# A change to a kernel

A Trainium2 kernel in Tile. Each change is traced through the code before it is run; then its result is given, and at the end why.

## The inputs

From the reference program:

~~~python
D_MODEL = 2048
BATCH = 1
SEQ = 256
DEPTH = 2
GRID_W = 64
CTX_LEN = 256
N_MIXERS = 3
EXPAND = 2
D_BRANCH = EXPAND * D_MODEL
FNET_GROUPS = 16
FNET_GROUP_DIM = D_BRANCH // FNET_GROUPS
ATTN_HEAD_DIM = 64
ATTN_Q_HEADS = D_BRANCH // ATTN_HEAD_DIM
ATTN_KV_HEADS = 8
ATTN_GROUP = ATTN_Q_HEADS // ATTN_KV_HEADS
WINDOW = 128
ATTN_BLOCK = 128
ROPE_BASE = 10000.0
GMLP_CHUNK = 128
GMLP_GROUPS = 16
GMLP_GROUP_DIM = D_BRANCH // GMLP_GROUPS
EPS = 1e-6
NEG_INF = -1e30
kernel_name = 'hybrid_fnet_swa_gmlp_prefix_dit'
_drawn_inputs = setup_inputs
def setup_inputs(seed: int = 0) -> dict:
    key = jax.random.key(seed)
    ks = jax.random.split(key, 18)
    n_of = [len(range(m, DEPTH, N_MIXERS)) for m in range(N_MIXERS)]
    kvw2 = 2 * ATTN_KV_HEADS * ATTN_HEAD_DIM
    def nrm(k, shape, s):
        return jax.random.normal(k, shape, jnp.float32) * s
    return {
        'x': nrm(ks[0], (BATCH, SEQ, D_MODEL), 1.0),
        'c': nrm(ks[1], (BATCH, D_MODEL), 1.0),
        'ctx': nrm(ks[2], (BATCH, CTX_LEN, D_MODEL), 1.0),
        'c_ctx': nrm(ks[3], (D_MODEL,), 1.0),
        'norm_g': 1.0 + nrm(ks[4], (DEPTH, D_MODEL), 0.02),
        'ada_w': nrm(ks[5], (DEPTH, D_MODEL, 3 * D_MODEL), 0.5 * D_MODEL ** -0.5),
        'ada_b': nrm(ks[6], (DEPTH, 3 * D_MODEL), 0.02),
        'w_out': nrm(ks[7], (DEPTH, D_BRANCH, D_MODEL), D_BRANCH ** -0.5),
        'fnet_w_in': nrm(ks[8], (n_of[0], D_MODEL, 2 * D_BRANCH), D_MODEL ** -0.5),
        'fnet_w_mix': nrm(ks[9], (n_of[0], FNET_GROUPS, FNET_GROUP_DIM, FNET_GROUP_DIM), FNET_GROUP_DIM ** -0.5),
        'attn_w_in': nrm(ks[10], (n_of[1], D_MODEL, 2 * D_BRANCH + kvw2), D_MODEL ** -0.5),
        'attn_sink': nrm(ks[11], (n_of[1], ATTN_Q_HEADS), 0.5),
        'gmlp_w_in': nrm(ks[12], (n_of[2], D_MODEL, 3 * D_BRANCH), D_MODEL ** -0.5),
        'gmlp_w_s': nrm(ks[13], (n_of[2], GMLP_GROUPS, GMLP_CHUNK, GMLP_CHUNK), GMLP_CHUNK ** -0.5),
        'gmlp_b_s': 1.0 + nrm(ks[14], (n_of[2], GMLP_GROUPS, GMLP_CHUNK), 0.02),
        'gmlp_ln_g': 1.0 + nrm(ks[15], (n_of[2], D_BRANCH), 0.02),
        'gmlp_ln_b': nrm(ks[16], (n_of[2], D_BRANCH), 0.02),
        'final_g': 1.0 + nrm(ks[17], (D_MODEL,), 0.02),
    }
def setup_inputs(seed=0):
    import zlib
    import numpy as np
    out = dict(_drawn_inputs(seed))
    spreads = {}
    factors = {'ctx': 4.084, 'norm_g': 8.0, 'ada_b': 4.499, 'attn_sink': 8.0, 'final_g': 2.823}
    for name, (base, spread) in spreads.items():
        noise = np.random.default_rng([zlib.crc32(name.encode()), seed]).standard_normal(out[name].shape)
        drawn = base * np.exp(spread * noise) if base else spread * noise
        out[name] = __import__('jax').numpy.asarray(drawn.astype(out[name].dtype))
    for name, factor in factors.items():
        out[name] = (out[name] * factor).astype(out[name].dtype)
    return out
~~~

## The kernel

This version passes the check below. Parts that the changes do not touch are left out, as marked.

~~~python
from contextlib import ExitStack, nullcontext
import numpy as np
import concourse.bass as bass
import concourse.tile as tile
from concourse import mybir
from concourse._compat import with_exitstack
from concourse.masks import make_identity
F32 = mybir.dt.float32
F32R = mybir.dt.float32r
AF = mybir.ActivationFunctionType
ALU = mybir.AluOpType
AX = mybir.AxisListType
P = 128
D = 2048
KT = D // P
DB = 4096
NB = DB // P
N = 256
G = 16
GD = 256
NE = 6
EPS = 1e-6
@with_exitstack
def tile_dit(ctx: ExitStack, tc: tile.TileContext, a: dict, out: bass.AP):
    nc = tc.nc
    V, S, PE, GP = nc.vector, nc.scalar, nc.tensor, nc.gpsimd
    const = ctx.enter_context(tc.tile_pool(name="const", bufs=1))
    rawp = ctx.enter_context(tc.tile_pool(name="raw", bufs=3))
    wsp = ctx.enter_context(tc.tile_pool(name="ws", bufs=6))
    actp = ctx.enter_context(tc.tile_pool(name="act", bufs=20))
    pp = ctx.enter_context(tc.tile_pool(name="ps", bufs=8, space=bass.MemoryType.PSUM))
    dram = ctx.enter_context(tc.tile_pool(name="dram", bufs=1, space=bass.MemoryType.DRAM))
    def psum():
        return pp.tile([P, 512], F32, tag="ps", name="ps")
    def raw(src, q=None):
        t = rawp.tile([P, D], F32, tag="raw", name="raw")
        n = src.shape[-1]
        last_dma[0] = (q or nc.sync).dma_start(t[:, :n], src).ins
        return t
    last_dma = [None]
    def act(dt=F32):
        return actp.tile([P, 512], dt, tag="act", name="act")
    def cload(name, shape, q=None, pool=const):
        t = pool.tile(shape, F32, tag=name, name=name)
        (q or nc.gpsimd).dma_start(t, a[name])
        return t
    def split(h, l, src):
        S.copy(h, src)
        V.tensor_tensor(l, src, h.bitcast(F32), op=ALU.subtract)
    def ws(name, dt=F32):
        return wsp.tile([P, 1024], dt, tag="ws", name=name)
    def half_split(t, i):
        h, l = ws("wh", F32R), ws("wl", F32R)
        cast[0] = S.copy(h, t[:, i * 1024 : (i + 1) * 1024]).ins
        V.tensor_tensor(l, t[:, i * 1024 : (i + 1) * 1024], h.bitcast(F32), op=ALU.subtract)
        return h, l
    cast = [None]
    def ws_split(t):
        return [half_split(t, i) for i in range(2)]
    def mm3(o, wh, wl, xh, xl, start, stop):
        PE.matmul(o, wh, xh, start=start, stop=False)
        PE.matmul(o, wh, xl, start=False, stop=False)
        return PE.matmul(o, wl, xh, start=False, stop=stop).ins
    epsd = const.tile([P, 1], F32, name="epsd")
    GP.memset(epsd, EPS)
    def root(r, v, t, src, bias=None, between=lambda: None):
        first = S.activation(t, src, AF.Sqrt, bias=epsd if bias is None else bias, scale=1.0 / D).ins
        vi = V.tensor_scalar(v, src, 1.0 / D, EPS if bias is None else bias, op0=ALU.mult, op1=ALU.add).ins
        with tc.issue_after(vi):
            between()
        V.reciprocal(r, t)
        V.tensor_tensor(t, r, r, op=ALU.mult)
        V.scalar_tensor_tensor(t, t, -0.5, v, op0=ALU.mult, op1=ALU.mult)
        return first, V.scalar_tensor_tensor(r, t, 1.5, r, op0=ALU.add, op1=ALU.mult).ins
    ident = const.tile([P, P], F32, name="ident")
    make_identity(nc, ident)
    ones = const.tile([P, 1], F32, name="ones")
    GP.memset(ones, 1.0)
    mhalf = const.tile([P, 4], F32, name="mhalf")
    GP.memset(mhalf, -0.5)
    def bcast_rows(r4, dst):
        o = psum()
        for t in range(4):
            PE.matmul(o[:, t * P : (t + 1) * P], r4[:, t : t + 1].broadcast_to([P, P]), ident, start=True, stop=True)
        S.copy(dst, o)
    gs0 = const.tile([P, KT, 2], F32, name="gs0")
    sh0 = const.tile([P, KT, 2], F32, name="sh0")
    gt0 = const.tile([P, KT, 2], F32, name="gt0")
    gs1 = const.tile([P, KT, 2], F32, name="gs1")
    sh1 = const.tile([P, KT, 2], F32, name="sh1")
    gt1 = const.tile([P, KT, 1], F32, name="gt1")
# ... lines 92 to 95 left out
    root_set = const.tile([P, 1], F32, name="root_set")
    S.activation(root_set, epsd, AF.Sqrt)
    sel = const.tile([P, 2], F32, name="sel")
    V.tensor_reduce(sel, ident.rearrange("p (c s) -> p s c", s=32)[:, 0:2, :], axis=AX.X, op=ALU.add)
    def load_uh(g, kh, ld=raw):
        v = ld(a["wu"][g, kh])[:, : 8 * 2 * 127].rearrange("p (k s c) -> p k s c", k=8, s=2)
        m = wsp.tile([P, 8, 127], F32, tag="ws", name="wm")
        V.tensor_tensor(m, v[:, :, 0, :], v[:, :, 1, :], op=ALU.subtract)
        V.tensor_tensor(v[:, :, 0, :], v[:, :, 0, :], v[:, :, 1, :], op=ALU.add)
        return v[:, :, 0, :], m
    def wf(name, dt=F32):
        return wfp.tile([P, 1024], dt, tag="wf", name=name)
    def split_uh(v, m, nms=("m", "p")):
        fl = {}
        for nm, t in [(nm, {"m": m, "p": v}[nm]) for nm in nms]:
            l, h = (wf(f"w{nm}{x}", F32R)[:, : 8 * 127].rearrange("p (k c) -> p k c", k=8) for x in "lh")
            split(h, l, t)
            fl[nm] = (h, l)
        return fl
    def raw_u(src):
        ucnt[0] += 1
        if ucnt[0] % 4:
            return raw(src)
        t = rawu.tile([P, D], F32, tag="rawu", name="rawu")
        nc.sync.dma_start(t[:, : src.shape[-1]], src)
        return t
    ucnt = [0]
    def load_u(g):
        return [split_uh(*f) for f in [load_uh(g, kh, raw_u) for kh in range(2)]]
    lay0 = ctx.enter_context(ExitStack())
    adap = lay0.enter_context(tc.tile_pool(name="ada", bufs=1))
    hxp = lay0.enter_context(tc.tile_pool(name="hx", bufs=14))
    c32 = adap.tile([P, KT, 32], F32, name="c32")
# ... lines 129 to 131 left out
    def hxt(dt=F32):
        return hxp.tile([P, 512], dt, tag="hx", name="hx")
    def h_tile(k):
        return hxt(F32R) if k in outer else act(F32R)
    r_bc = adap.tile([P, 512], F32, name="r_bc")
# ... lines 137 to 140 left out
    sx = sta.enter_context(tc.tile_pool(name="sx", reuse_waits="tile", bufs=1))
    zd = [dram.tile([P, 512], F32, name=f"zd{b}") for b in range(NE)]
    wu0 = []
    with tc.tile_pool(name="st", reuse_waits="tile", bufs=1, side="right") as st, ExitStack() as sts:
        dm = sx.tile([P, 2, N], F32, name="dm")
        ss = st.tile([P, 4, 4], F32, name="ss")
        rr = st.tile([P, 4], F32, name="rr")
        f0 = st.tile([P, KT, 2], F32, name="f0")
        sh16 = st.tile([P, KT, 2], F32, name="sh16")
# ... lines 150 to 152 left out
        def raw_st(src):
            n = ring[0] % ring[1]
            ring[0] += 1
            if n < 3:
                t = rawp.tile([P, D], F32, tag="raw", name="raw")
            elif n < 5:
                t = st.tile([P, D], F32, tag="raw2", name="raw2", bufs=2)
            else:
                t = r3[0].tile([P, D], F32, tag="raw3", name="raw3")
            load(t[:, : src.shape[-1]], src)
            return t
        def load(dst, src):
            with tc.issue_after(last_dma[0]) if last_dma[0] else nullcontext():
                last_dma[0] = nc.sync.dma_start(dst, src).ins
        extp = []
        def ext(dt=F32):
            return extp[0].tile([P, 512], dt, tag="ext", name="ext")
# ... lines 170 to 174 left out
        def ada_load(n):
            i, which, kg = strips[n]
            adat[n] = raw_st(a["awp"][which, i, kg])
        for t in range(4):
            xn.append(sx.tile([P, D], F32, tag="xn", name="xn", bufs=4))
# ... lines 180 to 186 left out
        def pinned():
            return tc.issue_after(pe_end[0]) if pe_end[0] else nullcontext()
        def square(t, n=2, b=0):
            w = 2048 // n
            for c, f in enumerate((S, V)):
                dump = wsp.tile([P, 1024], F32, tag="ws", name="dump")[:, 0:w]
                x = xn[t][:, (b + c) * w : (b + c + 1) * w]
                o = ss[:, t, b + c : b + c + 1]
                if f is S:
                    S.activation(dump, x, AF.Square, accum_out=o)
                else:
                    V.tensor_tensor_reduce(dump, x, x, 1.0, 0.0, ALU.mult, ALU.add, o)
        def norm(s, between=lambda: None, under=lambda: None):
            q = slice(2 * s, 2 * s + 2)
            s2 = st.tile([P, 2], F32, name=f"s2{s}")
            with tc.issue_after(rend[0]) if s else nullcontext():
                V.tensor_reduce(s2, ss[:, q, 0 : 2 if s else 4], axis=AX.X, op=ALU.add)
            v, r, t = (st.tile([P, 2], F32, name=f"r{n}{s}") for n in "vrt")
            chain = root(r, v, t, s2, None, between)[1]
            dh = sx.tile([P, 2, N], F32R, name=f"dh{s}")
            dl = sx.tile([P, 2, N], F32R, name=f"dl{s}")
# ... lines 208 to 217 left out
        def xsplit(t, c):
            h, l = (sx.tile([P, 512], F32R, tag=f"xs{j}", name=f"xs{j}", bufs=4) for j in range(2))
            split(h, l, xn[t][:, c * 512 : (c + 1) * 512])
            xs[t, c] = (h, l)
        def dft(s, c):
            xv = [xs.pop((2 * s + tt, c)) for tt in range(2)]
            dh, dl = dd[s]
            for kp in (2 * c, 2 * c + 1):
                o = psum()
                for kk in range(2):
                    for tt in range(2):
                        q = slice((kp % 2) * N + kk * P, (kp % 2) * N + (kk + 1) * P)
                        pe_end[0] = mm3(o[:, kk * N : (kk + 1) * N], xv[tt][0][:, q], xv[tt][1][:, q], dh[:, tt, :], dl[:, tt, :], tt == 0, tt == 1)
                rawx[kp][s] = act()
                S.copy(rawx[kp][s], o)
        xT = [[None, None] for _ in range(8)]
        def turn_x(s, kps):
            o = {kp: psum() for kp in kps}
            for tt in range(2):
                for kp in kps:
                    for kk in range(2):
                        pe_end[0] = PE.transpose(o[kp][:, kk * N + tt * P : kk * N + (tt + 1) * P], xn[2 * s + tt][:, (2 * kp + kk) * P : (2 * kp + kk + 1) * P], ident).ins
            return o
        def copy_x(s, kp, o):
            xT[kp][s] = hxt() if kp < 4 else act()
            if kp % 2:
                S.copy(xT[kp][s], o)
            else:
                V.tensor_copy(xT[kp][s], o)
        def x_load(kp):
            t = xT[kp][1] = hxt()
            load(t.rearrange("p (k n) -> p k n", k=2), a["xT"][:, 2 * kp : 2 * kp + 2, N : 2 * N])
# ... lines 250 to 264 left out
        def rows_of(which):
            r = st.tile([P, 512], F32, tag="rows", name="rows")
            S.copy(r, oa.pop(which))
            return r
        def turn():
# ... lines 270 to 276 left out
            mod = st.tile([P, 4, 2], F32, tag="mod", name="mod")
# ... lines 278 to 284 left out
        def z_load(i):
            if i:
                t = [wf("wr"), wf("wr"), (ws if i == 2 else wf)("wr")]
            else:
                t = [sx.tile([P, D], F32, tag="xn", name="xn", bufs=4) for _ in range(2)]
                t = [t[0][:, 0:1024], t[0][:, 1024:2048], t[1][:, 0:1024]]
            for j in range(2):
                load(t[j], a["wz0"][i, :, j * 1024 : (j + 1) * 1024])
            load(t[2].rearrange("p (b c) -> p b c", b=NE - 4), a["wz"][0 : NE - 4, :, i * 512 : (i + 1) * 512].rearrange("b p c -> p b c"))
            return t
        def z_split(i, t):
            h, l = ((wf if i % 2 else ws)(n, F32R) for n in ("wh", "wl"))
            split(h, l, t)
            return h, l
        def z_w(i, t, half):
            p = z_split(i, t[half])
            if half == 0:
                q = z_split(i, t[2])
                zb[i] = [tuple(x[:, b * 512 : (b + 1) * 512] for x in q) for b in range(NE - 4)]
            for j in (2 * half, 2 * half + 1):
                zw[4 * i + j] = [
                    *(tuple(t[:, (j % 2) * 512 + b * P : (j % 2) * 512 + (b + 1) * P] for t in p) for b in range(4)),
                    *(tuple(t[:, j * P : (j + 1) * P] for t in q) for q in zb[i]),
                ]
# ... lines 309 to 311 left out
        def z_x(k):
            h, l = (ext(F32R), ext(F32R)) if k else (hxt(F32R), hxt(F32R))
            for s in range(2):
                q = slice(s * N, (s + 1) * N)
                t = xT[k // 2][s][:, (k % 2) * N : (k % 2 + 1) * N]
                V.scalar_tensor_tensor(t, t, gs0[:, k, s : s + 1], r_bc[:, q], op0=ALU.mult, op1=ALU.mult)
                S.activation(h[:, q], t, AF.Identity, bias=sh0[:, k, s : s + 1])
                z_l[k] = V.scalar_tensor_tensor(l[:, q], t, sh0[:, k, s : s + 1], h[:, q].bitcast(F32), op0=ALU.add, op1=ALU.subtract).ins
            zx[k] = (h, l)
        def z_step(k, bs=range(NE)):
            if not zo:
                zo.extend(psum() for _ in range(NE))
            with pinned():
                for b in bs:
                    pe_end[0] = mm3(zo[b], *zw[k][b], *zx[k], k == 0, k == KT - 1)
            if NE - 1 in bs:
                zx.pop(k)
# ... lines 329 to 408 left out
        wfp = us.enter_context(tc.tile_pool(name="wfp", reuse_waits="tile", bufs=8))
        extp.append(sts.enter_context(tc.tile_pool(name="extp", reuse_waits="tile", bufs=10, side="right")))
        r3.append(sts.enter_context(tc.tile_pool(name="raw3", reuse_waits="tile", bufs=1, side="right")))
        ub = us.enter_context(tc.tile_pool(name="ub", reuse_waits="tile", bufs=1))
        ch = ub.tile([P, 4, P], F32R, name="ch")
        cl = ub.tile([P, 4, P], F32R, name="cl")
        ring[:] = 0, 6
        for i in range(4):
            for j in range(4):
# ... lines 418 to 436 left out
                if i == 2 and j == 2:
                    cst = wsp.tile([P, 4, P], F32, tag="ws", name="cst")
# ... lines 439 to 450 left out
    uc = us.enter_context(tc.tile_pool(name="uc", reuse_waits="tile", bufs=2, side="right"))
    mk = cload("mk", [96, G], pool=adap)
    wsr = wsp.tile([P, 512], F32, tag="ws", name="wsr")
# ... lines 454 to 459 left out
    ua = us.enter_context(tc.tile_pool(name="ua", reuse_waits="tile", bufs=2))
    def load_m(g):
        m = uc.tile([P, 2, GD], F32, tag="m", name="m", bufs=1) if g else wsp.tile([P, 2, GD], F32, tag="ws", name="m")
        (nc.scalar if g else nc.gpsimd).dma_start(m, a["wm"][g])
        mt = wsp.tile([P, 2, GD], F32, tag="ws", name="mt")
        lr = uc.tile([P, 2, GD], F32R, tag="ml", name="ml")
        mh = uc.tile([P, 2, GD], F32R, tag="mh", name="mh")
# ... lines 467 to 477 left out
        pqh = ua.tile([P, 512], F32R, tag="pqh", name="pqh")
        pql = ua.tile([P, 512], F32R, tag="pql", name="pql")
        split(pqh, pql, o)
        sp = ua.tile([96, GD], F32R, tag="sp", name="sp")
# ... lines 482 to 485 left out
    fd = [dram.tile([P, 512], F32, name=f"fd{b}") for b in range(NB)]
    rawu = us.enter_context(tc.tile_pool(name="rawu", reuse_waits="tile", bufs=1))
    up = us.enter_context(tc.tile_pool(name="up", reuse_waits="tile", bufs=2))
    asp = up.tile([96, 2, 130], F32R, name="asp", bufs=1)
    for g in range(G):
        w = load_u(g) if g else wu0
        if g == 0:
            am = []
            for i in range(2):
                mh = up.tile([P, 2, P], F32R, name=f"mh{i}", bufs=1)
                ml = up.tile([P, 2, P], F32R, name=f"ml{i}", bufs=1)
# ... lines 497 to 503 left out
        def part(xs, ks=range(KT)):
            for nm, c0, c1 in xs:
                if nm not in oa:
                    oa[nm] = psum()[0:127, 0 : 2 * (c1 - c0)].rearrange("p (s j) -> p s j", s=2)
            for k in ks:
                for nm, c0, c1 in xs:
                    wh, wl = w[k // 8][nm]
                    h, l = hx[k]
                    mm3(oa[nm], wh[:, k % 8, :], wl[:, k % 8, :], h[:, :, c0:c1], l[:, :, c0:c1], k == 0, k == KT - 1)
# ... lines 513 to 517 left out
        if g == 0:
# ... lines 519 to 522 left out
            osl = up.tile([32, 2, 130], F32, name="osl", bufs=1)
            S.copy(osl, o2[32:64])
            osp = up.tile([32, 2, 130], F32, name="osp", bufs=1)
# ... lines 526 to 537 left out
        ph = up.tile([127, 2, 130], F32R, tag="aph", name="aph")
        pl = up.tile([127, 2, 130], F32R, tag="apl", name="apl")
        split(ph, pl, oa["p"])
        def mix(g=g, mh=mh, ml=ml, ph=ph, pl=pl, pqh=pqh, pql=pql, sp=sp):
            for db in range(2):
# ... lines 543 to 551 left out
                gsb = up.tile([P, 2, P], F32, tag="gsb", name="gsb")
                S.copy(gsb, gv)
                ft = up.tile([P, 2, N], F32, tag="ft", name="ft")
# ... lines 555 to 561 left out
    def ada_done(i):
        layer, which, dst = ((0, 2, gt0), (1, 1, gs1), (1, 0, sh1), (1, 2, gt1))[i]
        ns = dst.shape[-1]
        V.tensor_tensor(dst, acc[:, i, 0, :, 0:ns], acc[:, i, 1, :, 0:ns], op=ALU.add)
        V.tensor_tensor(dst, dst, adab[:, layer, which, :, 0:ns], op=ALU.add)
        if (layer, which) == (1, 1):
            V.scalar_tensor_tensor(dst, dst, 1.0, ng[:, 1], op0=ALU.add, op1=ALU.mult)
    def ada_jobs():
        for pieces in ((0,), (1, 2, 3)):
            for kh in range(2):
                cb = adat.tile([P, 2, 1024], F32, tag="cb", name="cb")
# ... lines 573 to 589 left out
    adat = lay0.enter_context(tc.tile_pool(name="adat", bufs=1))
    junk = adat.tile([P, 1024], F32, name="junk")
    acc = adat.tile([P, 4, 2, KT, 2], F32, name="acc")
    with tc.tile_pool(name="yp", reuse_waits="tile", bufs=32) as ypool:
        ys = []
        for b in range(NB):
            y = ypool.tile([P, 512], F32, tag="y", name="y")
# ... lines 597 to 599 left out
        def make_hs(k):
            xt = act()
            hs_end[2] = nc.gpsimd.dma_start(xt, a["xT"][:, k, :]).ins
            h, l = h_tile(k), h_tile(k)
            for s in range(2):
                q = slice(s * N, (s + 1) * N)
                t = xt[:, q]
                V.scalar_tensor_tensor(t, t, gs0[:, k, s : s + 1], r_bc[:, q], op0=ALU.mult, op1=ALU.mult)
                hs_end[1] = S.activation(h[:, q], t, AF.Identity, bias=sh0[:, k, s : s + 1]).ins
                hs_end[0] = V.scalar_tensor_tensor(l[:, q], t, sh0[:, k, s : s + 1], h[:, q].bitcast(F32), op0=ALU.add, op1=ALU.subtract).ins
            hs.append((h, l))
        with tc.tile_pool(name="zp", reuse_waits="tile", bufs=2) as zp:
            def z_out(b, o):
                y = ys[b]
                z = zp.tile([P, 512], F32, tag="z", name="z")
                S.activation(z, o, AF.Silu)
                V.tensor_tensor(y, y, z, op=ALU.mult)
                if b >= NE + 4:
                    with tc.issue_after(hs_end[0]) if b < NE + 8 else nullcontext():
                        for _ in range(2 if b % 4 == 2 else 1):
                            next(ada)
            o4 = [psum() for _ in range(4)]
            for kg in range(4):
                wr = rawp.tile([P, D], F32, tag="raw", name="raw")
# ... lines 624 to 641 left out
            for b in range(NE):
                z = zp.tile([P, 512], F32, tag="z", name="z")
# ... lines 644 to 658 left out
        def y_split0(i):
            for j in range(2):
                h, l = hxt(F32R), hxt(F32R)
                split(h, l, ys[i % 16 * 2 + j])
                yy[i, j] = (h, l)
# ... lines 664 to 686 left out
        for i in range(32):
# ... lines 688 to 700 left out
            if i == 31:
                kv_raw = raw(a["wkv"][0])
                kv_h = wsp.tile([P, 1024], F32R, tag="ws", name="wh")
                kv_l = wsp.tile([P, 1024], F32R, tag="ws", name="wl")
# ... lines 705 to 713 left out
    x1d = dram.tile([2, P, D], F32, name="x1d")
    gated = dram.tile([1, D], F32, name="gated")
    vd = dram.tile([8, 32, 16, 64], F32, name="vd")
    def x1_turn(tb, c):
        o = psum()
        for j in range(4):
            p_end[0] = PE.transpose(o[:, j * P : (j + 1) * P], x1[c * 4 + j][:, tb * P : (tb + 1) * P], ident).ins
        turned.append((tb, c, o))
    def x1_out(tb, c, o, pool=None):
        t = pool.tile([P, 512], F32, tag="xo", name="xo", bufs=4) if pool else act()
        S.copy(t, o)
        nc.scalar.dma_start(x1d[tb, :, c * 512 : (c + 1) * 512], t)
# ... lines 726 to 728 left out
    gr = const.tile([KT, P], F32, name="gr")
# ... lines 730 to 737 left out
        for _ in range(2):
# ... lines 739 to 744 left out
    qr, qv, qt = (const.tile([P, 4], F32, name=f"q{n}") for n in "rvt")
# ... lines 746 to 750 left out
        for _ in range(2):
            x1_out(*turned.pop(0))
    with tc.issue_after(p_end[0]):
        for tb in range(2):
# ... lines 755 to 765 left out
        for tb in range(2):
            x1_turn(tb, 3)
    lay0.close()
    l1c = ctx.enter_context(tc.tile_pool(name="l1c", reuse_waits="tile", bufs=1))
# ... lines 770 to 772 left out
    nsink = l1c.tile([P, 64], F32, name="nsink")
    V.tensor_scalar(nsink, sink, -1.0, None, op0=ALU.mult)
    def roped(dst, src, tb, pool, tag="rt", eng=V):
        t2 = pool.tile([P, 512], F32, tag=tag, name="rt")
        sv = src.rearrange("p (h d) -> p h d", d=64)
        eng.tensor_tensor(dst.rearrange("p (h d) -> p h d", d=64), sv, rope[:, 0, tb, :].unsqueeze(1).broadcast_to([P, 8, 64]), op=ALU.mult)
        s4 = src.rearrange("p (h a t i) -> p h a t i", a=2, t=2, i=16)
        t4 = t2.rearrange("p (h a t i) -> p h a t i", a=2, t=2, i=16)
        sn = rope[:, 1, tb, :].rearrange("p (a t i) -> p a t i", a=2, t=2)
        for t in range(2):
            eng.tensor_tensor(t4[:, :, :, t, :], s4[:, :, :, 1 - t, :], sn[:, :, t, :].unsqueeze(1).broadcast_to([P, 8, 2, 16]), op=ALU.mult)
        eng.tensor_tensor(dst, dst, t2, op=ALU.add)
    with tc.tile_pool(name="h1", reuse_waits="tile", bufs=16) as h1p:
        hx1 = []
        kT = []
        with tc.tile_pool(name="kvp", reuse_waits="tile", bufs=2) as kvp:
            hc1 = []
            for k in range(KT):
                hx = h1p.tile([P, 512], F32R, tag="h1", name="h1")
                hc = kvp.tile([P, 512], F32R, tag="h1c", name="h1c", bufs=16)
                t = kvp.tile([P, 512], F32, tag="ht", name="ht")
# ... lines 794 to 821 left out
            for tb in range(4):
                t = kvp.tile([P, 512], F32, tag="v", name="v", bufs=4)
# ... lines 824 to 826 left out
                t = kvp.tile([P, 512], F32, tag="kr", name="kr", bufs=4)
# ... lines 828 to 841 left out
        oA, curw, kg1, yh = [], [None], [0], []
        with tc.tile_pool(name="ye", reuse_waits="tile", bufs=6) as yep, ExitStack() as ats:
            at = ats.enter_context(tc.tile_pool(name="at", reuse_waits="tile", bufs=2))
# ... lines 845 to 847 left out
            def w1_next():
                n = kg1[0]
                kg1[0] += 1
                if n % 2 == 0:
                    raw1[0] = raw(a["wo1a"][n // 2])
                return half_split(raw1[0], n % 2)
            def y_split(k):
                if k < 6:
                    t = yep.tile([P, 512], F32R, tag='ye', name='ye')
                elif k < 14 or 26 <= k < 28:
                    t = act(F32R)
                else:
                    t = (h1p if k < 26 else fin[0]).tile([P, 512], F32R, tag="h1" if k < 26 else "ys", name="ys", bufs=16 if k < 26 else 6)
                split(t[:, 0:N], t[:, N : 2 * N], y1[k // 2][:, (k % 2) * N : (k % 2 + 1) * N])
                yh.append(t)
            def o1_step(k, os_, wh, wl):
                while len(yh) <= min(k + 2, NB - 1) and (len(yh) < 28 or fin):
                    y_split(len(yh))
                for tb in range(2):
                    mm3(os_[tb], yh[k][:, tb * P : (tb + 1) * P], yh[k][:, N + tb * P : N + (tb + 1) * P], wh, wl, k == 0, k == NB - 1)
            now, posts, rests, turns = [-1], [], [], {}
            def prep_kk(hk):
                kkh = at.tile([P, 512], F32R, tag="kkh", name="kkh")
                kkl = at.tile([P, 512], F32R, tag="kkl", name="kkl")
                b = (hk % 2) * 64
                src = kT[hk // 2][b : b + 64, :]
                with tc.issue_after(kk_hold[0]) if hk < 2 else nullcontext():
                    for c in (0, 64):
                        S.copy(kkh[c : c + 64, :], src)
                for c in (0, 64):
                    (GP if hk else V).tensor_tensor(kkl[c : c + 64, :], src, kkh[b : b + 64, :].bitcast(F32), op=ALU.subtract)
                kk[hk] = (kkh, kkl)
            def finish_q(hk, oq):
                qr = []
                for tb in range(2):
                    t = act()
                    if hk == 0:
                        roped(t, oq[tb], tb, actp, "act")
                    else:
                        t0 = act()
                        S.copy(t0, oq[tb])
                        roped(t, t0, tb, actp, "act", GP)
                    qr.append(t)
                if now[0] < 0:
# ... lines 892 to 898 left out
            def q_turn(p2, qr):
                o = psum()
                for pr in range(2):
                    for tb in range(2):
                        c = (p2 * 2 + pr) * P
                        PE.transpose(o[:, (pr * 2 + tb) * P : (pr * 2 + tb + 1) * P], qr[tb][:, c : c + P], ident)
                return o
            def q_cast(hk, p2, o):
                qa = at.tile([P, 512], F32R, tag="qa", name="qa")
                qb = at.tile([P, 512], F32R, tag="qb", name="qb")
                S.copy(qa[0:64, :], o[0:64, :])
                S.copy(qb[64:128, :], o[64:128, :])
                def low():
                    V.tensor_tensor(qa[64:128, :], o[0:64, :], qa[0:64, :].bitcast(F32), op=ALU.subtract)
                    V.tensor_tensor(qb[0:64, :], o[64:128, :], qb[64:128, :].bitcast(F32), op=ALU.subtract)
                qq[hk, p2] = (qa, qb)
                second(low)
            def units():
# ... lines 917 to 923 left out
                for kind, n in order:
                    if kind == "q":
                        oq = []
                        for kg in range(4):
                            for i in range(2):
                                yield kind, n, kg * 2 + i, oq
                    elif kind == "o":
                        yield kind, n, 0, None
                    else:
# ... lines 933 to 940 left out
            def prep(u):
                kind, n, i, _ = u
                if kind == "o":
                    if i == 1:
                        return None
                    return w1_next()
                src = (kind, n, i // 2)
                if src not in raws1:
                    raws1[src] = raw(a["wq"][n, i // 2] if kind == "q" else a["wz1"][n])
                return half_split(raws1[src], i % 2)
            ready = {}
            def w_cast(n):
                if n >= len(ulist) or n in ready:
                    return
                kind, b, i, _ = ulist[n]
# ... lines 956 to 960 left out
                else:
# ... lines 962 to 964 left out
                    t, i = raws1[src], i % 2
                h = ws("wh", F32R)
                cast[0] = S.copy(h, t[:, i * 1024 : (i + 1) * 1024]).ins
                ready[n] = [h, None, t[:, i * 1024 : (i + 1) * 1024]]
            def w_low(n):
                if n < len(ulist) and ready[n][1] is None:
                    ready[n][1] = ws("wl", F32R)
                    V.tensor_tensor(ready[n][1], ready[n][2], ready[n][0].bitcast(F32), op=ALU.subtract)
            def w_prep(n):
                w_cast(n)
                w_low(n)
            def second(f):
                if now[0] < 0:
                    f()
                else:
                    rests.append((now[0], f))
            def post(f):
                if now[0] < 0:
                    f()
                else:
                    posts.append((now[0] + 1, f))
            def emit_unit():
# ... lines 987 to 993 left out
                if kind == "o":
                    if n == 0 and i == 0:
                        oA.extend([psum(), psum()])
                    for i in range(2):
                        o1_step(n * 2 + i, oA, *(t[:, i * 512 : (i + 1) * 512] for t in w))
                    return
                wh, wl = w
                if kind == "q":
                    if i == 0:
                        o += [psum(), psum()]
                    for j in range(2):
                        k = i * 2 + j
                        q = slice(j * 512, (j + 1) * 512)
                        for tb in range(2):
                            mm3(o[tb], hx1[k][:, tb * P : (tb + 1) * P], hx1[k][:, N + tb * P : N + (tb + 1) * P], wh[:, q], wl[:, q], k == 0, k == KT - 1)
                    if i == 7:
                        post(lambda: finish_q(n, o))
                else:
                    if i == 0:
                        o.append(psum())
                    for k in range(i * 8, i * 8 + 8):
                        q = slice((k % 8) * P, (k % 8 + 1) * P)
                        for part in (0, 1) if k < KT - 1 else (1, 0):
                            if part == 0:
                                PE.matmul(o[0], wh[:, q], hx1[k], start=k == 0, stop=k == KT - 1)
                            else:
                                PE.matmul(o[0][:, 0:N], wl[:, q], hx1[k][:, 0:N], start=False, stop=False)
                    if i == 1:
                        post(lambda: finish_z(n, o[0]))
            def finish_z(n, o):
                if n % 4 == 0:
                    szs[n // 4] = at.tile([P, 4, N], F32, tag="th", name="th", bufs=1)
                th = szs[n // 4][:, n % 4, :]
                zs = at.tile([P, N], F32, tag="zs", name="zs", bufs=3)
                S.copy(zs, o[:, N : 2 * N])
                def total():
                    V.tensor_tensor(zs, o[:, 0:N], zs, op=ALU.add)
                    S.activation(th, zs, AF.Tanh, scale=0.5)
                    rests.append((now[0] + 1, lambda: V.scalar_tensor_tensor(th, th, 1.0, zs, op0=ALU.add, op1=ALU.mult)))
                second(total)
# ... lines 1034 to 1047 left out
            def s_max(i):
                so = hds[i]
                mx = at.tile([P, 2], F32, tag="mx", name="mx")
                for tb in range(2):
                    V.tensor_tensor_reduce(so[tb], so[tb], mask[:, tb, :], -0.125, nsink[:, i : i + 1], ALU.add, ALU.min, mx[:, tb : tb + 1])
                hds[i] = mx, so
            def s_exp(i):
                mx, so = hds[i]
                pt = at.tile([P, 2, 512], F32, tag="p", name="p")
                sm = at.tile([P, 2], F32, tag="sm", name="sm")
                es = at.tile([P, 2], F32, tag="es", name="es")
                for tb in range(2):
                    S.activation(pt[:, tb, :], so[tb], AF.Exp, bias=mx[:, tb : tb + 1], scale=-1.0, accum_out=sm[:, tb : tb + 1])
                S.activation(es, mx, AF.Exp, bias=sink[:, i : i + 1])
                hds[i] = pt, sm, es
            def s_norm(i):
                pt, sm, es = hds.pop(i)
                V.tensor_tensor(sm, sm, es, op=ALU.add)
                V.reciprocal(sm, sm)
                for tb in range(2):
                    S.activation(pt[:, tb, :], pt[:, tb, :], AF.Copy, scale=sm[:, tb : tb + 1])
                pts[i] = pt
            pall = at.tile([P, 2, 16, 4, 2, 32], F32, tag="pall", name="pall", bufs=1)
            vrep = [None]
            def load_v(hk):
                vrep[0] = at.tile([P, 16, 64], F32, tag="vr", name="vr", bufs=1)
                for b in range(4):
                    nc.gpsimd.dma_start(vrep[0][b * 32 : b * 32 + 32], vd[hk])
            def x_turn(i):
                V.transpose(pall[:, i % 2, :, i // 2 % 4].rearrange("p b t i -> p t b i"), pts.pop(i).rearrange("p t (b j) -> p t b j", j=32))
            def stage_o(oo, half):
                for b in range(half * 8, half * 8 + 8):
                    for hh in range(2):
                        for g in range(4):
                            q = slice(g * 32, g * 32 + 32)
                            PE.matmul(oo[g][hh * 64 : hh * 64 + 64, 0:N], vrep[0][q, b, :], pall[q, hh, b].rearrange("p k t i -> p (k t i)"), start=b == 0, stop=b == 15)
            def emit_y(hk, oo):
                th = szs.pop(hk)
                for p2 in range(2):
                    y1.append(act())
                    for g in range(4):
                        dst, z = (x.rearrange("p k (t g i) -> p k t g i", t=2, g=4)[:, :, :, g, :] for x in (y1[-1].rearrange("p (k n) -> p k n", k=2), th[:, p2 * 2 : p2 * 2 + 2]))
                        src = oo[g][:, p2 * P : (p2 + 1) * P].rearrange("p (k t i) -> p k t i", k=2, t=2)
                        V.scalar_tensor_tensor(dst, src, 0.5, z, op0=ALU.mult, op1=ALU.mult)
# ... lines 1092 to 1099 left out
            def run(jobs):
                for p in [p for p in jobs if p[0] <= now[0]]:
                    jobs.remove(p)
                    p[1]()
            early = (16, 24, 32, 40, 48, 56)
            share = (1, 2, 2, 2, 2, 2, 2, 2)
            with tc.manual_schedule(engines=engines):
# ... lines 1107 to 1113 left out
                for i in range(64):
                    now[0], m = i, share[i % 8] + (i > 61 or i == 2)
                    oo = None
                    s_max(i)
# ... lines 1118 to 1127 left out
                    run(rests)
                    if i % 8 == 0 and i:
                        oo = [psum() for _ in range(4)]
                        stage_o(oo, 0)
# ... lines 1132 to 1138 left out
                    if i in early:
                        while len(yh) < 2 * early.index(i) + 2:
                            y_split(len(yh))
                    for _ in range(m - 1):
                        w_low(pos[0] + 2)
# ... lines 1144 to 1155 left out
            with tc.tile_pool(name="fin", reuse_waits="tile", bufs=1) as fp:
                fin.append(fp)
                gbc = fp.tile([P, D], F32, name="gbc")
                nc.gpsimd.dma_start(gbc, gated.broadcast_to([P, D]))
                x2 = []
                for tb in range(2):
                    x2.append([act() for _ in range(4)])
                    for c in range(4):
                        nc.gpsimd.dma_start(x2[tb][c], x1d[tb, :, c * 512 : (c + 1) * 512])
                fg = fp.tile([P, D], F32, name="fg")
                nc.gpsimd.dma_start(fg, a["fg"].broadcast_to([P, D]))
                ss = fp.tile([P, 10], F32, name="ss")
                def evac(tb, cb, o):
                    q, t, x = slice(cb * 512, (cb + 1) * 512), act(), x2[tb][cb]
                    V.tensor_tensor(t, o, gbc[:, q], op=ALU.mult)
                    V.tensor_tensor(x, x, t, op=ALU.add)
                    S.activation(t, x, AF.Square, accum_out=ss[:, tb * 4 + cb : tb * 4 + cb + 1])
                    GP.tensor_tensor(x, x, fg[:, q], op=ALU.mult)
                def part(tb, j, o):
                    q, t, x = slice(1536 + j * 256, 1792 + j * 256), act()[:, 0:256], x2[tb][3][:, j * 256 : (j + 1) * 256]
                    V.tensor_tensor(t, o, gbc[:, q], op=ALU.mult)
                    V.tensor_tensor(x, x, t, op=ALU.add)
                    S.activation(t, x, AF.Square, accum_out=ss[:, 8 + j : 9 + j])
                def known(tb, w, src, b):
                    t = fp.tile([P, 1], F32, tag=f"kn{w}{tb}", name="kn")
                    if w > 1:
                        V.tensor_reduce(t, src, axis=AX.X, op=ALU.add)
                        src = t
                    u = fp.tile([P, 1], F32, tag=f"ku{w}{tb}", name="ku")
                    V.tensor_scalar(u, src, 1.0 / D, b, op0=ALU.mult, op1=ALU.add)
                    return u
                for k in range(28, NB, 2):
                    w = w1_next()
                    for i in range(2):
# ... lines 1190 to 1193 left out
                for kg in range(16):
                    w = ws_split(raw(a["wo1b"][kg]))
                    for j in range(2):
                        k = kg * 2 + j
                        wh, wl = w[j]
                        for tb in range(2):
                            for c in range(2):
                                q = slice(c * 512, (c + 1) * 512)
                                mm3(o[tb][c], yh[k][:, tb * P : (tb + 1) * P], yh[k][:, N + tb * P : N + (tb + 1) * P], wh[:, q], wl[:, q], k == 0, k == NB - 1)
                for tb in range(2):
                    for c in range(2):
                        evac(tb, 1 + c, o[tb][c])
                o = [psum() for _ in range(2)]
                def step(k, tb, wh, wl, q=slice(0, 512)):
                    mm3(o[tb][:, q], yh[k][:, tb * P : (tb + 1) * P], yh[k][:, N + tb * P : N + (tb + 1) * P], wh[:, q], wl[:, q], k == 0, k == (NB - 1, NB - 5)[tb])
                def finish(tb, col, base):
                    r, v, t = (fp.tile([P, 1], F32, name=f"f{n}{tb}") for n in "rvt")
                    root(r, v, t, ss[:, col : col + 1], base)
                    if tb:
                        scale(0, first[0], (0, 1, 3))
                        scale(1, r, (2, 0, 3, 1))
                    else:
                        scale(0, r, (2,))
                        first.append(r)
                first = []
                def scale(tb, r, cs):
                    for c in cs:
                        t = x2[tb][c]
                        if c == 3 and tb:
                            V.scalar_tensor_tensor(t, t, r, fg[:, c * 512 : (c + 1) * 512], op0=ALU.mult, op1=ALU.mult)
                        elif c == 2 or tb and c == 1:
                            V.tensor_scalar(t, t, r, None, op0=ALU.mult)
                        else:
                            S.activation(t, t, AF.Copy, scale=r)
                        (nc.scalar if tb and c == 1 else nc.sync).dma_start(out[tb * P : (tb + 1) * P, c * 512 : (c + 1) * 512], t)
                held = []
                for kg in range(8):
                    t = raw(a["wo1c"][kg])
                    if kg < 5:
                        w = [(h[:, q], l[:, q]) for h, l in ws_split(t) for q in (slice(0, 512), slice(512, 1024))]
                    else:
                        w = []
                        for i in range(2):
                            if kg * 2 + i < 13:
                                for j in range(2):
                                    h, l = act(F32R), act(F32R)
                                    split(h, l, t[:, (i * 2 + j) * 512 : (i * 2 + j + 1) * 512])
                                    w.append((h, l))
                            else:
                                h, l = half_split(t, i)
                                w += [(h[:, q], l[:, q]) for q in (slice(0, 512), slice(512, 1024))]
                    for j in range(4):
                        step(kg * 4 + j, 0, *w[j])
                        if kg < 5:
                            step(kg * 4 + j, 1, *w[j])
                        else:
                            held.append((kg * 4 + j, w[j]))
                evac(0, 3, o[0])
                base = [known(tb, 3, ss[:, tb * 4 : tb * 4 + 3], EPS) for tb in range(2)]
                S.activation(ss[:, 9:10], epsd, AF.Sqrt)
                finish(0, 3, base[0])
                for k, w in held[:-4]:
                    step(k, 1, *w)
                t, x = act(), x2[1][3]
                V.tensor_tensor(t, o[1], gbc[:, 1536:2048], op=ALU.mult)
                V.tensor_tensor(x, x, t, op=ALU.add)
                for j in range(2):
                    oh = psum()[:, 0:256]
                    for i, (k, (wh, wl)) in enumerate(held[-4:]):
                        q = slice(j * 256, (j + 1) * 256)
                        mm3(oh, yh[k][:, P : 2 * P], yh[k][:, N + P : 2 * N], wh[:, q], wl[:, q], i == 0, i == 3)
                    part(1, j, oh)
                    if j == 0:
                        last = known(1, 1, ss[:, 8:9], base[1][:, 0:1])
                finish(1, 9, last)
def _perm():
    j = np.arange(N)
    return np.where(j <= 128, j, 384 - j)
def _tables():
# ... lines 1273 to 1291 left out
    an = (pos[:, :, None] * inv[None, None, :]).astype(f64)
    cs = np.stack([np.cos(an), np.cos(an)], 2).reshape(N, 64)
    sn = np.stack([-np.sin(an), np.sin(an)], 2).reshape(N, 64)
    t["rope"] = np.stack([cs, sn]).reshape(2, 2, P, 64).transpose(2, 0, 1, 3)
    q0, q1 = tok[:P], tok[P:]
    mask = np.zeros((P, 2, 512), f64)
# ... lines 1298 to 1302 left out
def _layout(i):
# ... lines 1304 to 1307 left out
    xp = np.concatenate([x[perm], ctx[perm]], 0)
    m["x2"] = xp
    m["xT"] = ac(xp.T.reshape(KT, P, 512).transpose(1, 0, 2))
    feat = lambda v: v.reshape(v.shape[:-1] + (-1, P))
    m["cc"] = ac(np.stack([i["c"][0].reshape(KT, P), i["c_ctx"].reshape(KT, P)], -1).transpose(1, 0, 2))
    b = i["ada_b"].reshape(2, 3, KT, P).transpose(3, 0, 1, 2)
# ... lines 1314 to 1328 left out
    m["wz0"] = ac(wf[:, DB : DB + 512].reshape(4, 4, P, 512).transpose(0, 2, 1, 3).reshape(4, P, D))
    m["wz"] = ac(wf[:, DB + 512 :].reshape(KT, P, NB - 4, P).transpose(2, 1, 0, 3).reshape(NB - 4, P, D))
    wo = i["w_out"][0]
    m["wo0"] = ac(wo.reshape(16, 2, P, 2, 1024).transpose(3, 0, 2, 1, 4).reshape(2, 16, P, D))
# ... lines 1333 to 1337 left out
    m["wq"] = ac(wa[:, :DB].reshape(4, 4, P, 8, 512).transpose(3, 0, 2, 1, 4).reshape(8, 4, P, D))
    m["wz1"] = ac(wa[:, DB + 1024 :].reshape(KT, P, NB, P).transpose(2, 1, 0, 3).reshape(NB, P, D))
    w1 = i["w_out"][1]
    for nm, c0, kn, cn in (("wo1a", 0, 4, 512), ("wo1b", 512, 2, 1024), ("wo1c", 1536, 4, 512)):
        m[nm] = ac(w1[:, c0 : c0 + cn].reshape(NB // kn, kn, P, cn).transpose(0, 2, 1, 3).reshape(NB // kn, P, D))
    m["sink"] = ac(np.broadcast_to(i["attn_sink"][0], (P, 64)))
    m["fg"] = ac(i["final_g"].reshape(1, D))
    return m
_OUT = (N, D)
def kernel(**inputs):
    import concourse.bacc as bacc
    from concourse.bass_utils import run_bass_kernel_spmd
    inputs = {k: np.asarray(v) for k, v in inputs.items()}
    arrays = _layout(inputs)
    nc = bacc.Bacc("TRN2", target_bir_lowering=False, num_devices=1)
    aps = {k: nc.dram_tensor(f"in_{k}", v.shape, F32, kind="ExternalInput").ap() for k, v in arrays.items()}
    out = nc.dram_tensor("out_0", _OUT, F32, kind="ExternalOutput").ap()
    with tile.TileContext(nc, schedule_with_timeline_sim=True) as tc:
        tile_dit(tc, aps, out)
    r = run_bass_kernel_spmd(nc, [{f"in_{k}": v for k, v in arrays.items()}], core_ids=[0])
    return r.results[0]["out_0"][np.argsort(_perm())][None]
~~~

## The check

Each version is built for the chip and then run in the instruction-level simulator with its race detector on. The run must end, and the outputs must be finite and agree with the reference within bounds. A version can fail by a data race, a semaphore race, a deadlock, NaN or inf, wrong values, a read of memory that it has not written, or a refusal by the build. The simulator fills memory that was never written with NaN and refuses most reads of bytes that still belong to an earlier tile. Tile gives a tile its slot at its first write; tiles of one tag take their slots in the order in which the code first writes them, while other ready work may be reordered; a deadlock over slots is found when the kernel is built.

## Change 1, to the kernel above

~~~diff
--- before.py
+++ after.py
@@ -1165,17 +1165,22 @@
                 fg = fp.tile([P, D], F32, name="fg")
                 nc.gpsimd.dma_start(fg, a["fg"].broadcast_to([P, D]))
                 ss = fp.tile([P, 10], F32, name="ss")
+                def add(x, o, q):
+                    V.tensor_tensor(o, o, gbc[:, q], op=ALU.mult)
+                    V.tensor_tensor(x, x, o, op=ALU.add)
+                def square(x, n):
+                    dump = fp.tile([P, 512], F32, tag="dump", name="dump", bufs=2)
+                    S.activation(dump[:, 0 : x.shape[-1]], x, AF.Square, accum_out=ss[:, n : n + 1])
                 def evac(tb, cb, o):
-                    q, t, x = slice(cb * 512, (cb + 1) * 512), act(), x2[tb][cb]
-                    V.tensor_tensor(t, o, gbc[:, q], op=ALU.mult)
-                    V.tensor_tensor(x, x, t, op=ALU.add)
-                    S.activation(t, x, AF.Square, accum_out=ss[:, tb * 4 + cb : tb * 4 + cb + 1])
-                    GP.tensor_tensor(x, x, fg[:, q], op=ALU.mult)
+                    q, x = slice(cb * 512, (cb + 1) * 512), x2[tb][cb]
+                    add(x, o, q)
+                    square(x, tb * 4 + cb)
+                    if cb < 3:
+                        GP.tensor_tensor(x, x, fg[:, q], op=ALU.mult)
                 def part(tb, j, o):
-                    q, t, x = slice(1536 + j * 256, 1792 + j * 256), act()[:, 0:256], x2[tb][3][:, j * 256 : (j + 1) * 256]
-                    V.tensor_tensor(t, o, gbc[:, q], op=ALU.mult)
-                    V.tensor_tensor(x, x, t, op=ALU.add)
-                    S.activation(t, x, AF.Square, accum_out=ss[:, 8 + j : 9 + j])
+                    x = x2[tb][3][:, j * 256 : (j + 1) * 256]
+                    add(x, o, slice(1536 + j * 256, 1792 + j * 256))
+                    square(x, 8 + j)
                 def known(tb, w, src, b):
                     t = fp.tile([P, 1], F32, tag=f"kn{w}{tb}", name="kn")
                     if w > 1:
@@ -1205,23 +1210,15 @@
                         evac(tb, 1 + c, o[tb][c])
                 o = [psum() for _ in range(2)]
                 def step(k, tb, wh, wl, q=slice(0, 512)):
-                    mm3(o[tb][:, q], yh[k][:, tb * P : (tb + 1) * P], yh[k][:, N + tb * P : N + (tb + 1) * P], wh[:, q], wl[:, q], k == 0, k == (NB - 1, NB - 5)[tb])
+                    return mm3(o[tb][:, q], yh[k][:, tb * P : (tb + 1) * P], yh[k][:, N + tb * P : N + (tb + 1) * P], wh[:, q], wl[:, q], k == 0, k == (NB - 1, NB - 5)[tb])
                 def finish(tb, col, base):
                     r, v, t = (fp.tile([P, 1], F32, name=f"f{n}{tb}") for n in "rvt")
                     root(r, v, t, ss[:, col : col + 1], base)
-                    if tb:
-                        scale(0, first[0], (0, 1, 3))
-                        scale(1, r, (2, 0, 3, 1))
-                    else:
-                        scale(0, r, (2,))
-                        first.append(r)
-                first = []
-                def scale(tb, r, cs):
-                    for c in cs:
+                    for c in (2, 0, 3, 1):
                         t = x2[tb][c]
-                        if c == 3 and tb:
+                        if c == 3:
                             V.scalar_tensor_tensor(t, t, r, fg[:, c * 512 : (c + 1) * 512], op0=ALU.mult, op1=ALU.mult)
-                        elif c == 2 or tb and c == 1:
+                        elif c == 2:
                             V.tensor_scalar(t, t, r, None, op0=ALU.mult)
                         else:
                             S.activation(t, t, AF.Copy, scale=r)
@@ -1243,7 +1240,7 @@
                                 h, l = half_split(t, i)
                                 w += [(h[:, q], l[:, q]) for q in (slice(0, 512), slice(512, 1024))]
                     for j in range(4):
-                        step(kg * 4 + j, 0, *w[j])
+                        tb0_end = step(kg * 4 + j, 0, *w[j])
                         if kg < 5:
                             step(kg * 4 + j, 1, *w[j])
                         else:
@@ -1252,16 +1249,16 @@
                 base = [known(tb, 3, ss[:, tb * 4 : tb * 4 + 3], EPS) for tb in range(2)]
                 S.activation(ss[:, 9:10], epsd, AF.Sqrt)
                 finish(0, 3, base[0])
-                for k, w in held[:-4]:
-                    step(k, 1, *w)
-                t, x = act(), x2[1][3]
-                V.tensor_tensor(t, o[1], gbc[:, 1536:2048], op=ALU.mult)
-                V.tensor_tensor(x, x, t, op=ALU.add)
+                with tc.issue_after(tb0_end):
+                    for k, w in held[:-4]:
+                        held_end = step(k, 1, *w)
+                add(x2[1][3], o[1], slice(1536, 2048))
                 for j in range(2):
                     oh = psum()[:, 0:256]
-                    for i, (k, (wh, wl)) in enumerate(held[-4:]):
-                        q = slice(j * 256, (j + 1) * 256)
-                        mm3(oh, yh[k][:, P : 2 * P], yh[k][:, N + P : 2 * N], wh[:, q], wl[:, q], i == 0, i == 3)
+                    with tc.issue_after(held_end):
+                        for i, (k, (wh, wl)) in enumerate(held[-4:]):
+                            q = slice(j * 256, (j + 1) * 256)
+                            held_end = mm3(oh, yh[k][:, P : 2 * P], yh[k][:, N + P : 2 * N], wh[:, q], wl[:, q], i == 0, i == 3)
                     part(1, j, oh)
                     if j == 0:
                         last = known(1, 1, ss[:, 8:9], base[1][:, 0:1])
~~~

### Trace

1. The hunks, in order.
- Hunk 1: new `add` gates the PSUM tile `o` in place and adds it into `x`. New `square` writes to a new tag `dump` in pool `fin` (`bufs=2`, [128, 512] fp32). `evac` and `part` drop their `act()` scratch. The GpSimd `fg` multiply runs only for `cb < 3`.
- Hunk 2: `step` returns its last matmul. `finish` scales its own `tb` over chunks `(2, 0, 3, 1)`; `scale` and `first` go; `c == 3` takes `r` and `fg` for both `tb`.
- Hunk 3: `tb0_end` keeps the last `tb = 0` matmul into `o[0]`.
- Hunk 4: the `held[:-4]` matmuls into `o[1]` queue behind `tb0_end`; `add` replaces the two-line gate; the `oh` groups queue behind `held_end`.

2. Is the in-place operand legal? `V.tensor_tensor(o, o, gbc[:, q], op=ALU.mult)` has one PSUM input (`o`), one SBUF input (`gbc`) and an fp32 PSUM output. The Trainium skill, "PSUM — Partial Sum Buffer", allows VectorE 4-byte writes to PSUM and warns that a second PSUM tensor input reads as zeros. Here the first mention of `o` is the output. `V.tensor_tensor(x, x, o, op=ALU.add)` also has one PSUM input. Both are the form of `s_max`, `tensor_tensor_reduce(so[tb], so[tb], mask...)`, and both meet the rule directly. GpSimd touches only `x` and `fg`, both in SBUF.

3. Does the gated value get spoiled by, or spoil, a later accumulation? VectorE writes leave the written-bits alone, so a matmul without `start` after `add` would add onto gated data. The callers, one by one:
- `o[tb][c]` of the `wo1b` loop ends at `k == NB - 1` = 31 before `evac(tb, 1 + c, ...)`; `o` is then rebound to two new `psum()` tiles.
- `o[0]` receives k = 0..31 and `evac(0, 3, o[0])` follows; no matmul names `o[0]` afterwards.
- `o[1]` receives k = 0..19 for kg < 5. `held` has kg = 5, 6, 7, so k = 20..31; `held[:-4]` is k = 20..27, and stop is `NB - 5` = 27. `add(x2[1][3], o[1], ...)` comes after it, and k = 28..31 go to `oh`.
- Each `oh = psum()[:, 0:256]` is a fresh tile opened with `i == 0` as start.
A later tile in any of these banks opens with start, which clears the bits, so it overwrites. The `cb = 0` evacuation falls in lines 1190 to 1193, left out; `oA` stops at `k == NB - 1` in `o1_step`.

4. Is there a bank conflict? `add` reads and writes `o` on VectorE only; ScalarE's `square` reads `x` in SBUF. TensorE writes `o[1]` while VectorE works on `o[0]`, and `oh` of j = 1 while VectorE works on `oh` of j = 0. These are distinct live tiles of tag `ps`, each a full 2 KiB bank. Within one tile the multiply depends on the last matmul through Tile's tracking.

5. Is `fg` applied exactly once to every chunk?
- Chunks 1 and 2, both `tb`: `evac` with `cb < 3` multiplies by `fg`; `finish` applies only `r` (`tensor_scalar` for c = 2, `Copy` with `scale=r` for c = 1). Once.
- Chunk 0: `finish` applies only `r`, as before, and `evac` with cb = 0 keeps its `fg` multiply.
- Chunk (0, 3): before, `evac(0, 3)` applied `fg` and `scale(0, first[0], ...)` took the `Copy` branch. Now `evac` skips it and `finish(0, ...)` takes `scalar_tensor_tensor(t, t, r, fg[:, 1536:2048])`. Once.
- Chunk (1, 3): `add` and `part` apply no `fg`; `finish(1, ...)` does. Once.
All eight output blocks are stored: `(2, 0, 3, 1)` for each of two calls, rows `tb * 128`, columns `c * 512`.

6. Do the sums of squares land where they are read? `square(x, tb * 4 + cb)` fills columns 0..2 and 4..6, then 3 from `evac(0, 3)`. `base[tb]` reduces `ss[:, tb*4 : tb*4+3]`. `finish(0, 3, base[0])` reads column 3. `part(1, 0)` writes column 8, `last` reads `ss[:, 8:9]`, `part(1, 1)` writes column 9 over the table-warming `Sqrt`, and `finish(1, 9, last)` reads it. Column 7 is neither written nor read. In `part`, `x` is 256 wide, `slice(1536 + j*256, 1792 + j*256)` is 256 wide, `oh` is 256 wide, and `dump[:, 0:256]` matches. The square is taken before `fg` or `r` touch `x`; those writes depend on that read.

7. Does the name `square` clash with the earlier `square(t, n=2, b=0)`? Both are locals of `tile_dit`, so the second `def` rebinds the name. The earlier one serves layer 0, traced before pool `fin` opens; the remaining calls use two arguments. `part` is already rebound the same way at this point.

8. Can the `dump` ring block? It is written by ScalarE and never read, up to nine times: seven `evac` calls and two `part` calls. A slot's release depends only on its one writer. Write 3 takes the slot of write 1, and write 9 that of write 7, both earlier in the tag's order. No cycle runs through it, and no unwritten byte of it is read.

9. Does SBUF hold? `fin` has `gbc` 8 KiB, `fg` 8 KiB, `ys` 6 × 2 KiB = 12 KiB and small tiles; `dump` adds 4 KiB, about 32 KiB. The other printed pools: `raw` 24, `ws` 24, `act` 40, `h1` 32, `ye` 12 KiB, `const` about 2: 134 KiB, so 166 KiB with `fin`. `l1c` and the life of `at` are partly left out. The printed tags of `at` are `pall` 16, `p` 8, `kkh`, `kkl`, `qa`, `qb` 16, `th` 4, `vr` 4, `zs` 3: about 51 KiB. With `at` open the passing code would total 213 KiB, above the 208 usable, so `at` cannot coexist with `fin` at full size. The margin is tens of KiB.

10. Does removing `act()` calls disturb the 20-slot `act` ring? Ten scratch allocations at most go away. Slots come from a free pool at first write, so fewer requests only lower demand. Remaining in the `wo1c` loop: kg = 5 gives 8 tiles, kg = 6 with i = 0 (12 < 13) gives 4, beside 8 `x2` tiles: 20 exactly. That count is unchanged and disagrees with nothing; the old `evac(0, 3)` scratch was a 21st request, which is now gone. The `yh` tiles held in `act` slots (k = 6..13, 26, 27) are last read by `tb = 1` matmuls: k = 6..13 within kg < 5, but k = 26, 27 only in `held[:-4]`.

11. Step 10's total needs correcting: `yh[26]` and `yh[27]` stay live, so 8 + 12 + 2 = 22 would exceed 20 if `x2` sat wholly resident with them. Recount: `kg * 2 + i < 13` is tested only for kg ≥ 5: 10, 11, 12 pass, each with 2 × 2 tiles, 12 tiles. The total of 22 stands only if all are live together. The last `act` pair serves k = 25 for `tb = 0`. A slot frees when k = 20 of `tb = 1` runs.

12. Does `issue_after(tb0_end)` now forbid that? `tb0_end` is the k = 31 matmul into `o[0]`. Every `held[:-4]` matmul is queued behind it. The weight tiles for k = 20..25 are released only after their `held` matmuls, `yh[26]` and `yh[27]` likewise, and every `x2` tile only after its store in `finish`, which needs `o[0]` complete. `t[:, 0:N]` and `t[:, N:2N]` share one tile, so `yh[26]`, `yh[27]` are two slots. The `tb = 0` group needs the k = 25 pair before k = 31. Live at that point: 8 + 2 + 12 = 22 > 20. In the passing code the scheduler could run held k = 20 early and free a pair. With the new edge, the k = 25 pair waits for a slot, the slot waits on held k = 20, which waits on `tb0_end`, which accumulates after k = 25. The cycle closes on every schedule.

13. The second `issue_after(held_end)` follows program order and adds no cycle.

14. Values, operands and space close cleanly. The `act` slot cycle of step 12 rests on printed lines and is met at build time. The forecast is a deadlock over slots found by the build.

Verdict before the run: it deadlocks (chance of passing: 12 in 100).

### Result

The version deadlocked.

~~~text
DeadlockException: Deadlock detected!
Tile act_16640 (needed by I-16642, InstTensorCopy from kernel.py::48) is waiting for a slot of tag 'act' (without tag= or offset=, a tile's tag is its name) of pool 'act' (bufs=20); all of that tag's slots are held by act_15609, act_15618, act_15789, act_15790, act_15791, act_15792, act_15797, act_15798, act_15799, act_15800, act_16606, act_16607, act_16610, act_16611, act_16614, act_16615, act_16618, act_16619, act_16636, act_16637.
If the tiles on a line above must be live at the same time, raise bufs= for their tag or give some of them another tag.
  line 1352, in kernel: with tile.TileContext(nc, schedule_with_timeline_sim=True) as tc:
~~~

## Trying a fix

Step 12 found this: `act_16640` is the k = 25 `h`; the 20 holders are `act_15609`, `act_15618` (`yh[26]`, `yh[27]`), eight `x2` and k = 20..24's ten. The repair supplies two slots: tag `ys` has `bufs=6`, printed use four.

~~~diff
--- before.py
+++ after.py
@@ -1234,5 +1234,5 @@
                             if kg * 2 + i < 13:
                                 for j in range(2):
-                                    h, l = act(F32R), act(F32R)
+                                    h, l = (fp.tile([P, 512], F32R, tag="ys", name="ys", bufs=6) if kg * 4 + i * 2 + j == 25 else act(F32R) for _ in range(2))
                                     split(h, l, t[:, (i * 2 + j) * 512 : (i * 2 + j + 1) * 512])
                                     w.append((h, l))
~~~

With the k = 25 pair in `ys`, `act` peaks at 2 + 8 + 10 = 20, and all k up to 31 can reach `tb0_end`. The last three `half_split` calls hold exactly six `ws` slots, all that tag has. `ys` holds k = 28..31 plus this pair, six of six, with no added space. The risk is that both rings are full, and that a left-out line likely takes none of these slots but might. Chance of passing: 86 in 100.

The patched version passed the check.

The pass confirms that two `ys` slots for the k = 25 pair break the cycle; the patched version was not run on a chip. That no left-out line needs those slots was a guess, which the pass bears out. The patch cures the fault for the check and gives up no edge of the change. As the code stands, `yh[26]` and `yh[27]` cannot take the two slots instead: the loop inside `fin` starts at k = 28, so `o1_step` needs both tiles before pool `fin` opens. No hunk was tested alone.

## Why change 1 failed

The rule comes from the code and the check: a slot returns only after its tile's last access, so a tile whose last reader is queued behind an instruction stays live up to it. With `with tc.issue_after(tb0_end):` the demand is 22 against 20. The kernel before the change has the same 22 tiles, and its `act()` scratch tiles besides, but no edge, so the held k = 20 step could run early and free its pair.

On a chip. The build stops while the instructions are being ordered, so no program exists and nothing reaches a chip.

The trace in hindsight. Steps 11 and 12 decided it, and they hold: 22 tiles against 20 slots, with every release behind `tb0_end`.

Step 10's "20 exactly" was false and step 11 corrected it to 22; its "21st request" falls with it. Step 9 gives `pall` as 16 KiB, but 2 × 16 × 4 × 2 × 32 fp32 values are 32 KiB, so the `at` tags total about 67 KiB and the sum is 229 KiB, not 213; the conclusion of that step stands.

Steps 5 and 6 rested on left-out lines for chunk 0, and step 9 inferred the life of `at`. The patched version keeps `add`, `square`, `dump` and the `fg` move, which settles those doubts in the simulator.

To carry over. When an `issue_after` edge pushes the last readers of pooled tiles behind a later instruction, count every tile of that tag that must be live up to that instruction, long-lived ones from earlier phases included, against `bufs`. A count above `bufs` that passed only because the readers could run early becomes a slot cycle.
